# A change to a kernel

A Trainium2 kernel in Tile. Each change is traced through the code before it is run; then its result is given, and at the end why.

## The inputs

From the reference program:

~~~python
D_MODEL = 2048
BATCH = 1
SEQ = 256
DEPTH = 1
ATTN_HEADS = 16
ATTN_HEAD_DIM = D_MODEL // ATTN_HEADS
ATTN_WIDTH = ATTN_HEADS * ATTN_HEAD_DIM
DILATED_PATTERNS = ((128, 1), (512, 4), (2048, 16))
ATTN_BLOCK = 128
SSM_EXPAND = 2
SSM_INNER = SSM_EXPAND * D_MODEL
SSM_HEAD_DIM = 64
SSM_HEADS = SSM_INNER // SSM_HEAD_DIM
SSM_GROUPS = 8
SSM_STATE = 128
SSM_CONV = 4
SSM_CHUNK = 128
SSM_CONV_DIM = SSM_INNER + 2 * SSM_GROUPS * SSM_STATE
RMS_EPS = 1e-6
IN_SIZES = (ATTN_WIDTH, ATTN_WIDTH, ATTN_WIDTH, ATTN_WIDTH,
            SSM_INNER, SSM_CONV_DIM, SSM_HEADS, D_MODEL, D_MODEL)
N_IN = 4 * ATTN_WIDTH + SSM_INNER + SSM_CONV_DIM + SSM_HEADS + 2 * D_MODEL
kernel_name = 'hybrid_dilated_attn_ssd_block'
_drawn_inputs = setup_inputs
def setup_inputs(seed: int = 0) -> dict:
    key = jax.random.key(seed)
    ks = jax.random.split(key, 16)
    f32 = jnp.float32
    def dense(k, fan_in, fan_out):
        return jax.random.normal(k, (DEPTH, fan_in, fan_out), f32) * fan_in ** -0.5
    def gain(k, n):
        return 1.0 + 0.02 * jax.random.normal(k, (DEPTH, n), f32)
    x = jax.random.normal(ks[0], (BATCH, SEQ, D_MODEL), f32)
    norm_w = gain(ks[1], D_MODEL)
    w_in = dense(ks[2], D_MODEL, N_IN)
    conv_w = jax.random.normal(ks[3], (DEPTH, SSM_CONV, SSM_CONV_DIM), f32) * SSM_CONV ** -0.5
    conv_b = 0.01 * jax.random.normal(ks[4], (DEPTH, SSM_CONV_DIM), f32)
    u = jax.random.uniform(ks[5], (DEPTH, SSM_HEADS), f32)
    dt0 = jnp.exp(u * (math.log(0.1) - math.log(0.001)) + math.log(0.001))
    dt_bias = dt0 + jnp.log(-jnp.expm1(-dt0))
    a_log = jnp.log(jax.random.uniform(ks[6], (DEPTH, SSM_HEADS), f32, 1.0, 16.0))
    d_skip = gain(ks[7], SSM_HEADS)
    ssm_norm_w = gain(ks[8], SSM_INNER)
    w_attn_branch = dense(ks[9], ATTN_WIDTH, D_MODEL)
    w_ssm_branch = dense(ks[10], SSM_INNER, D_MODEL)
    w_out = dense(ks[11], D_MODEL, D_MODEL)
    final_norm_w = 1.0 + 0.02 * jax.random.normal(ks[12], (D_MODEL,), f32)
    return {'x': x, 'norm_w': norm_w, 'w_in': w_in, 'conv_w': conv_w, 'conv_b': conv_b,
            'dt_bias': dt_bias, 'a_log': a_log, 'd_skip': d_skip, 'ssm_norm_w': ssm_norm_w,
            'w_attn_branch': w_attn_branch, 'w_ssm_branch': w_ssm_branch, 'w_out': w_out,
            'final_norm_w': final_norm_w}
def setup_inputs(seed=0):
    import zlib
    import numpy as np
    out = dict(_drawn_inputs(seed))
    spreads = {}
    factors = {'norm_w': 3.446,
     'conv_b': 27.121,
     'd_skip': 64.0,
     'ssm_norm_w': 28.607,
     'final_norm_w': 8.424}
    for name, (base, spread) in spreads.items():
        noise = np.random.default_rng([zlib.crc32(name.encode()), seed]).standard_normal(out[name].shape)
        drawn = base * np.exp(spread * noise) if base else spread * noise
        out[name] = jnp.asarray(drawn.astype(out[name].dtype))
    for name, factor in factors.items():
        out[name] = (out[name] * factor).astype(out[name].dtype)
    return out
~~~

## The kernel

This version passes the check below. Parts that the changes do not touch are left out, as marked.

~~~python
from contextlib import ExitStack, nullcontext
import numpy as np
import concourse.bass as bass
import concourse.tile as tile
from concourse import mybir
from concourse._compat import with_exitstack
F32 = mybir.dt.float32
F32R = mybir.dt.float32r
AF = mybir.ActivationFunctionType
ALU = mybir.AluOpType
PSUM = bass.MemoryType.PSUM
P = 128
S = 256
D = 2048
NH = 16
INNER = 4096
GROUPS = 8
SH = 64
EPS = 1e-6
KT = D // P
UNIT = 1024
UK = 8
UB = 2
SCALE = float(P) ** -0.5
L_AHEAD = 120
M_AHEAD = 200
T_LAGS = 1, 1
W_BUFS, H_BUFS = 5, 4
N_WARM = 4
X_CUTS = ((0, 1), (1, 2), (2, 4), (4, 6), (6, 8), (8, 10))
N_FINE = 4
N_ACT_X = 1
DT_LAG, CB_LAG, TURN_LAG, GT_LAG, Y_LAG, S_LAG, M_LAG = 2, 5, 3, 2, 11, 2, 2
Y_AFTER = 0, 0
GS_BEFORE = {0: (0, 1), 4: (2,)}
A_ORDERS = {0: (0, 1, 2, 4, 3, 6, 5, 7), 2: (0, 2, 1, 4, 3, 6, 5, 7)}
V_ORDERS = {0: (0, 1, 2, 4, 3, 5, 6, 7), 2: (0, 2, 1, 4, 3, 5, 6, 7)}
G_ORDERS = {c: (0, 2, 1, 4, 3, 5, 6, 7) for c in (0, 2)}
O_LEFT = {0: {0: (0, 3), 4: (1, 5)}, 2: {}}
O_ORDERS = {0: (0, 1, 2, 4, 3, 6, 5, 7), 2: None}
RX_UNITS = {c: 16 + c for c in range(1, 8)}
NEG = -1.0e30
S_QUADS = {
    ("ssm", 0): (5, 7, 8, 10, 11, 13), ("ssm", 2): (3, 5, 7, 8, 10, 11, 13),
    ("v", 0): (2, 4, 5, 6), ("v", 2): (2, 4, 5, 6), ("ga", 0): (2, 4, 5, 6), ("ga", 2): (2, 4, 5, 6),
    ("attn", 0): (2, 4, 6), ("attn", 2): (2, 4, 6), ("out", 0): (3, 5), ("out", 2): (3, 5),
}
SX_Y = S_QUADS[("ssm", 2)]
Y_SPARE = {q: int(q in S_QUADS[("ssm", 0)] and q in S_QUADS[("ssm", 2)]) for q in SX_Y}
SX_X = (2, 4, 5, 6)
O_BEHIND = 7, 14, 15, 17
SUMS_ATT = [(t, q) for t in [(n, c) for n in ("ga", "attn", "out") for c in (0, 2)] for q in S_QUADS[t]]
ATT_QUADS = sorted({*S_QUADS[("attn", 0)], *S_QUADS[("attn", 2)]})
SUMS_SSM = [(t, q) for t in (("ssm", 0), ("ssm", 2), ("v", 0), ("v", 2)) for q in S_QUADS[t]]
SUM_UNITS = 2, 9, 16
LEFT_EVERY, ATT_EVERY = 11, 4
SUM_LAG = 3
OFF_Q, OFF_K, OFF_V, OFF_ZA = 0, D, 2 * D, 3 * D
OFF_ZS = 4 * D
OFF_X = OFF_ZS + INNER
OFF_B = OFF_X + INNER
OFF_C = OFF_B + GROUPS * P
OFF_DT = OFF_C + GROUPS * P
OFF_GA = OFF_DT + SH
OFF_GS = OFF_GA + D
def weight_plan():
    plan = []
    def cols(tag, src, off, n_kt):
        plan.append((tag, "a", src, off, n_kt, P))
    def rows(tag, src, off, n_kt):
        plan.append((tag, "b", src, off, n_kt, 512))
    def pair(tag, src, off, n_kt):
        plan.append((tag, "p", src, off, n_kt, 1024))
    plan.append((("first", 0), "m", "w_in", (OFF_B, OFF_C, OFF_X, OFF_ZS), KT, 512))
    plan.append((("dt", 0), "a", "w_in", OFF_DT, KT, SH))
    for g in range(GROUPS):
        for c in GS_BEFORE.get(g, ()):
            rows(("gs", c), "w_in", OFF_GS + c * 512, KT)
        if g > 0:
# ... lines 80 to 85 left out
    for c in (0, 2):
        pair(("ssm", c), "w_ssm_branch", c * 512, 2 * KT)
    for c in (0, 2):
        pair(("v", c), "w_in", OFF_V + c * 512, KT)
# ... lines 90 to 93 left out
    for c in (0, 2):
        pair(("ga", c), "w_in", OFF_GA + c * 512, KT)
    for c in (0, 2):
        pair(("attn", c), "w_attn_branch", c * 512, KT)
    for c in (0, 2):
        pair(("out", c), "w_out", c * 512, KT)
    return plan
PLAN = weight_plan()
FIRST = {}
N_UNITS = 0
# ... lines 104 to 106 left out
def lay_weights(mats):
    out = np.empty((N_UNITS, P, UNIT), np.float32)
    for tag, form, src, off, n_kt, w in PLAN:
        if form == "m":
            m = np.concatenate([mats[src][:, o : o + P] for o in off], axis=1)
        else:
            m = mats[src][:, off : off + w]
        uk = UNIT // w
        n = n_kt // uk
        if form == "p":
            m = m.reshape(n // 2, 2, P, 2, 512)
            for q in range(n // 2):
                f = FIRST[tag] + 2 * q
                if q in S_QUADS[tag]:
                    out[f] = np.concatenate([m[q, 0, :, 0], m[q, 1, :, 0]], axis=1)
                    out[f + 1] = np.concatenate([m[q, 0, :, 1], m[q, 1, :, 1]], axis=1)
                else:
                    out[f : f + 2] = m[q].reshape(2, P, UNIT)
            continue
        out[FIRST[tag] : FIRST[tag] + n] = m.reshape(n, uk, P, w).transpose(0, 2, 1, 3).reshape(n, P, UNIT)
    return out
N_PK = 16 + 4 * 48 + 48 + 32 + 32 + 2
def lay_params(norm_w, conv_w, conv_b, ssm_norm_w, d_skip, dt_bias, a_log):
    pk = np.zeros((P, N_PK), np.float32)
    pk[:, 0:16] = norm_w.reshape(16, P).T
    pk[:, 16:208] = conv_w.reshape(4, 48, P).transpose(2, 0, 1).reshape(P, 192)
    pk[:, 208:256] = conv_b.reshape(48, P).T
    pk[:, 256:288] = ssm_norm_w.reshape(32, P).T
    pk[:64, 288:320] = d_skip.reshape(32, 2)[:, 0][None, :]
    pk[64:, 288:320] = d_skip.reshape(32, 2)[:, 1][None, :]
    pk[:SH, 320] = dt_bias
    pk[:SH, 321] = a_log
    return pk
N_CST = 384 * 3 + 128 * 3
# ... lines 141 to 146 left out
    m2 = (dist >= 0) & (dist % 4 == 0)
# ... lines 148 to 160 left out
def hybrid_block(ctx: ExitStack, tc: tile.TileContext, wall, xt, x, pk_d, cst_d, fw_d, out):
# ... lines 162 to 164 left out
    lead = ctx.enter_context(tc.tile_pool(name="lead", bufs=1))
    big = ctx.enter_context(tc.tile_pool(name="big", bufs=1))
    stream = ctx.enter_context(tc.tile_pool(name="stream", bufs=4))
    cpool = ctx.enter_context(tc.tile_pool(name="const", bufs=1))
    dram = ctx.enter_context(tc.tile_pool(name="dram", bufs=1, space=bass.MemoryType.DRAM))
    ps = ctx.enter_context(tc.tile_pool(name="ps", bufs=1, space=PSUM))
    pk = lead.tile([P, N_PK], F32, name="pk", tag="pk")
    half = lead.tile([P, 2], F32, name="half", tag="half")
    a_neg = lead.tile([SH, 1], F32, name="a_neg", tag="a_neg")
    cw = lead.tile([P, 240], F32, name="cw", tag="cw")
    XT = big.tile([P, KT, 2 * S], F32R, name="XT", tag="xm")
    cst = cpool.tile([P, N_CST - 768], F32, name="cst", tag="cst")
# ... lines 177 to 182 left out
    def bank(tag, bufs, name):
        return ps.tile([P, 512], F32, name=name, tag=tag, bufs=bufs)
# ... lines 185 to 188 left out
    def behind_unit(n, f):
        on_unit.setdefault(n, []).append(f)
    def ring(name):
        return stream.tile([P, UNIT], F32, name=name, tag="w", bufs=W_BUFS)
    def spill(kept, key, name, src, shape):
        kept[key] = dram.tile([P, *shape], F32, name=name, tag=name)
        nc.sync.dma_start(kept[key], src)
    def sum_jobs(jobs, units, places):
        def get(tag, q, t, b11, behind):
            n = FIRST[tag] + 2 * q
            for dst, src in ((t, wall[n + 1]), (b11, wall[n, :, :512])):
                gp.tensor_copy(dst[:, 0:1], behind)
                nc.sync.dma_start(dst, src)
        def add(tag, q, t, b11, res, behind):
            gp.tensor_copy(res[:, 0:1], behind)
            ve.tensor_tensor(res[:, :512], t[:, :512], b11, ALU.subtract)
            ve.tensor_tensor(res[:, 512:], t[:, 512:], res[:, :512], ALU.subtract)
            spill(presum, (tag, q), f"t_{tag[0]}{tag[1]}_{q}", res, [UNIT])
# ... lines 207 to 210 left out
    def load(n, cuts=(0, UNIT)):
        if n not in loaded:
            loaded[n] = stream.tile([P, UNIT], F32, name=f"w{n}", tag="w", bufs=W_BUFS)
        for a, b in zip(cuts, cuts[1:]):
            nc.sync.dma_start(loaded[n][:, a:b], wall[n, :, a:b])
    def unit(n, shape):
# ... lines 217 to 219 left out
        h = stream.tile([P, UNIT], F32R, name=f"h{n}", tag="h", bufs=H_BUFS)
        l = stream.tile([P, UNIT], F32R, name=f"l{n}", tag="l", bufs=H_BUFS)
# ... lines 222 to 230 left out
    def split(src, hi, lo, scale=1.0):
        ac.activation(hi, src, AF.Copy, scale=scale)
        if isinstance(scale, float):
            ve.tensor_tensor(lo, src, hi.bitcast(F32), ALU.subtract)
        else:
            ve.scalar_tensor_tensor(lo, src, scale, hi.bitcast(F32), ALU.mult, ALU.subtract)
    def blocks(t, c):
        return [t[:, i, (c + j) * 512 : (c + j + 1) * 512] for i in range(2) for j in range(2)]
    def kt_of(t, kt):
        return t[kt // 8][:, kt % 8, :] if isinstance(t, list) else t[:, kt, :]
    def two_kts(t, q):
        t, q = (t[q // 4], q % 4) if isinstance(t, list) else (t, q)
        return t[:, 2 * q : 2 * q + 2, :]
    now = [0]
    due = []
    def after(ticks, f, inside=0):
        due.append((now[0] + ticks + inside / 2, f))
    def run_due(until):
        while True:
            ready = [d for d in due if d[0] <= until]
            if not ready:
                break
            d = min(ready, key=lambda e: e[0])
            due.remove(d)
            d[1]()
    def tick(final=False):
        now[0] += 1
        run_due(float("inf") if final else now[0])
    def gemm_a(tag, xs_of, acc=None):
        tick()
        name = f"{tag[0]}{tag[1]}"
# ... lines 262 to 272 left out
    def gemm_dt(src):
# ... lines 274 to 280 left out
        for u, tag in enumerate("hl"):
            hl = stream.tile([P, UNIT], F32R, name=f"{tag}{n}", tag=tag, bufs=H_BUFS)
# ... lines 283 to 293 left out
        return acc
    def project(tag, acc=None):
        return gemm_a(tag, lambda kt: XT[:, kt, :], acc)
    def gemm_first(tag, prepare, load_on):
        name = f"{tag[0]}{tag[1]}"
        accs = [bank("g", 4, f"ps_{name}_{j}") for j in range(4)]
        for u in range(KT // UB):
# ... lines 301 to 306 left out
            for kk in range(UB):
                kt = u * UB + kk
                m = kt_of(yT, kt)
                for j, acc in enumerate(accs):
                    js = slice(j * P, (j + 1) * P)
                    pe.matmul(acc, h[:, kk, js], m, start=(kt == 0), stop=False)
                    pe.matmul(acc[:, S:], l[:, kk, js], m[:, :S], start=False, stop=(kt == KT - 1))
        return accs
    def evac(acc, out_ap, name, scale=1.0):
        lo = ev.tile([P, S], F32, name=f"lo_{name}", tag="lo", bufs=2)
        ac.activation(lo, acc[:, S:], AF.Copy, scale=scale)
        if scale == 1.0:
            ve.tensor_tensor(out_ap, acc[:, :S], lo, ALU.add)
        else:
            ve.scalar_tensor_tensor(out_ap, acc[:, :S], scale, lo, ALU.mult, ALU.add)
    def th_tile(name):
        if ev is ssm_pool[0]:
            return ev.tile([P, S], F32, name=f"th_{name}", tag="th", bufs=2)
        return lead.tile([P, S], F32, name=f"th_{name}", tag="pk")
    def half_silu(h, out_ap, name):
        th = th_tile(name)
        ac.activation(th, h, AF.Tanh)
        ve.scalar_tensor_tensor(out_ap, th, 1.0, h, ALU.add, ALU.mult)
    def gemm_b(tag, x_of, acc="g"):
        name = f"{tag[0]}{tag[1]}"
        accs = [bank(acc, 4 if acc == "g" else 2, f"ps_{name}_{i}") for i in range(2)]
        for u in range(KT // UB):
            if u % 2 == 0:
                tick()
            h, l = unit(FIRST[tag] + u, (UB, 512))
            for kk in range(UB):
                kt = u * UB + kk
                x = x_of(kt)
                for i in range(2):
                    xh = x[:, i * P : (i + 1) * P]
                    xl = x[:, S + i * P : S + (i + 1) * P]
                    pe.matmul(accs[i], xh, h[:, kk], start=(kt == 0), stop=False)
                    pe.matmul(accs[i], xh, l[:, kk], start=False, stop=False)
                    pe.matmul(accs[i], xl, h[:, kk], start=False, stop=(kt == KT - 1))
        return accs
    def keep_left(key, x, spare, t):
        sx = t.bitcast(F32R).rearrange("p (e n s) -> p e n s", e=2, n=4)[:, :, spare:]
        turn_x(sx, t.rearrange("p (n m) -> p n m", n=2), x, spare)
        spill(lefts, key, f"sxd_{key[0]}{key[1]}", sx.bitcast(F32), [2, 4 - spare, P])
    def plain_unit(tag, q):
        return FIRST[tag] + 2 * max(n for n in range(q + 1) if n not in S_QUADS[tag])
    def new_sx(pool, bufs, spare, name):
        return pool.tile([P, 2, 4 - spare, P], F32R, name=f"sx_{name}", tag=f"sx{spare}", bufs=bufs)
    def fetch_left(kept, pool, bufs, key, x, spare, u):
        def get(behind):
            sx = new_sx(pool, bufs, spare, f"{key[0]}{key[1]}")
            gp.tensor_copy(sx[:, 0, 0, 0:1], behind)
            nc.sync.dma_start(sx.bitcast(F32), lefts[key])
            kept[key[1]] = left_parts(sx, x, spare)
        behind_unit(u, get)
    def left_parts(sx, x, spare):
        parts = [(sx[:, 0, n], sx[:, 1, n]) for n in range(4 - spare)]
        return [(x[:, 0, P:S], x[:, 0, S + P :])] + parts if spare else parts
    def turn_x(sx, temp, x, spare=0):
        a = temp[:, 0].rearrange("p (k i s) -> p k i s", k=2, i=2)
# ... lines 367 to 369 left out
        a11, a21, a12, a22 = a[:, 0, 0], a[:, 0, 1], a[:, 1, 0], a[:, 1, 1]
        ve.tensor_tensor(s[:, 0], a21, a22, ALU.add)
        ve.tensor_tensor(s[:, 1], a21, a11, ALU.subtract)
        ve.tensor_tensor(s[:, 2], s[:, 0], a11, ALU.subtract)
        ve.tensor_tensor(s[:, 3], a12, s[:, 2], ALU.subtract)
        if spare:
            split(s[:, 0], x[:, 0, P:S], x[:, 0, S + P :])
        split(s[:, spare:], sx[:, 0], sx[:, 1])
        return left_parts(sx, x, spare)
    def gemm_pair(tag, x_of, n_kt, sxs, swap, extra={}, close=1, order=None):
        name = f"{tag[0]}{tag[1]}"
        quads = S_QUADS[tag]
        n_q = n_kt // 2
        first = FIRST[tag]
        tags = ("g", "g", "g", "g"), ("m1", "m1", "m2", "m2")
        e_tags, p_tags = tags[::-1] if swap else tags
        def banks(ts, s):
            return [bank(t, 4 if t == "g" else 2, f"{s}_{name}_{n}") for n, t in enumerate(ts)]
        def triple(acc, xh, xl, h, l, start, stop):
            pe.matmul(acc, xh, h, start=start, stop=False)
            pe.matmul(acc, xh, l, start=False, stop=False)
            pe.matmul(acc, xl, h, start=False, stop=stop)
        es = banks(e_tags, "ps")
        prods = []
        order = order or range(n_q)
        seven = [q for q in order if q in quads]
        for at, q in enumerate(order):
            tick()
            for f in extra.get(q, ()):
                f()
            ks = [x_of(2 * q + k) for k in range(2)]
            a = [[(x[:, i * P : (i + 1) * P], x[:, S + i * P : S + (i + 1) * P]) for x in ks] for i in range(2)]
            n = first + 2 * q
            if q not in quads:
                ready = [] if at <= n_q - close else ready
                ready += [(a, k, *unit(n + k, (2, 512))) for k in range(2)]
                if n_q - close <= at < n_q - 1:
                    continue
                steps = [(e, i, c) for e in ready for i in range(2) for c in range(2)]
                if at == n_q - 1:
                    steps.sort(key=lambda s: s[1:])
                for e, i, c in steps:
                    ae, k, h, l = e
                    triple(
                        es[2 * i + c], *ae[i][k], h[:, c], l[:, c],
                        start=(at == 0 and k == 0), stop=(at == n_q - 1 and e is ready[-1]),
                    )
                continue
            if not prods:
                prods = banks(p_tags, "pp")
            made = (tag, q) in presum
            wa, wb = ring(f"wa{n}"), ring(f"wb{n}")
            nc.sync.dma_start(wa, wall[n])
            if made:
                wt = ring(f"wt{n}")
                nc.sync.dma_start(wt, presum[tag, q])
                nc.sync.dma_start(wb[:, 512:], wall[n + 1, :, 512:])
            else:
                wt = wb
                nc.sync.dma_start(wb, wall[n + 1])
            def hl(where, suffix, tags, bufs):
                return [
                    where.tile([P, UNIT], F32R, name=f"{t}{suffix}{n}", tag=t, bufs=bufs) for t in tags
                ]
            def part(src, h, l):
                ac.activation(h, src, AF.Copy)
                ve.tensor_tensor(l, src, h.bitcast(F32), ALU.subtract)
            two = lambda t: t.rearrange("p (k m) -> p k m", k=2)
            with tc.high_priority(L_AHEAD):
                if not made:
                    ve.tensor_tensor(wt[:, :512], wt[:, :512], wa[:, :512], ALU.subtract)
                ha, la = hl(stream, "a", "hl", H_BUFS)
                part(wa, ha, la)
                hc, lc = hl(stream, "c", "hl", H_BUFS)
                part(wb[:, 512:], hc[:, :512], lc[:, :512])
                if not made:
                    ve.tensor_tensor(wt[:, 512:], wt[:, 512:], wt[:, :512], ALU.subtract)
                t2 = wt[:, 512:].unsqueeze(1).to_broadcast([P, 2, 512])
                ve.tensor_tensor(two(wa), two(wa), t2, ALU.subtract)
                ht, lt = hl(mul, "t", ("ht", "lt"), 2)
                part(wt, ht, lt)
                hu, lu = hl(mul, "u", ("ht", "lt"), 2)
                part(wa, hu, lu)
            sx = sxs[q]
            lo, hi = slice(0, 512), slice(512, 1024)
            go, end = q == seven[0], q == seven[-1]
            for acc, x, h, l, cs, own in (
                (prods[0], a[0][0], ha, la, lo, True),
                (es[0], a[0][1], ha, la, hi, False),
                (es[1], sx[3], hc, lc, lo, False),
                (prods[1], sx[0], ht, lt, lo, True),
                (prods[2], sx[2], ht, lt, hi, True),
                (prods[3], sx[1], hu, lu, lo, True),
                (es[2], a[1][1], hu, lu, hi, False),
            ):
                triple(acc, *x, h[:, cs], l[:, cs], start=(own and go), stop=(own and end))
        return es, prods
    def fold(prods, dst):
        d11, d12, d21, d22 = dst
        p1, p5, p6, p7 = prods
        ac.activation(d11, p1, AF.Copy)
        ac.activation(d22, p5, AF.Copy)
        ve.tensor_tensor(d12, p6, d11, ALU.add)
        ve.tensor_tensor(d21, p7, d12, ALU.add)
        ve.tensor_tensor(d12, d12, d22, ALU.add)
        ve.tensor_tensor(d22, d21, d22, ALU.add)
    def gates(tag, th, src, scales=(0.5, 0.5)):
        accs = gemm_b(tag, lambda kt: kt_of(src, kt))
        for i in range(2):
            ac.activation(th[:, i, tag[1] * 512 : tag[1] * 512 + 512], accs[i], AF.Tanh, scale=scales[i])
    def rsqrt_rows(sums, n, name):
        var = lead.tile([P, 2], F32, name=f"var_{name}", tag="var", bufs=1)
        ve.tensor_scalar(var, sums, 1.0 / n, EPS, ALU.mult, ALU.add)
        r = lead.tile([P, 2], F32, name=f"r_{name}", tag="rr", bufs=1)
        gp.tensor_tensor(r, var, half, ALU.pow)
        hr = lead.tile([P, 2], F32, name=f"hr_{name}", tag="hr", bufs=1)
        ve.tensor_scalar(hr, r, 0.5, None, ALU.mult)
        return r, hr
    def spread(r, name):
        diag = ev.tile([P, S], F32, name=f"diag_{name}", tag="eh", bufs=2)
        rb = bank("m2", 2, f"rb_{name}")
        for i in range(2):
            ve.tensor_scalar(diag[:, i * P : (i + 1) * P], ident, r[:, i : i + 1], None, ALU.mult)
            pe.matmul(rb[:, i * P : (i + 1) * P], ones, diag[:, i * P : (i + 1) * P], start=True, stop=True)
        return rb
    xr = big.tile([P, KT, S], F32, name="xr", tag="yo1a")
    early = big.tile([P, 13, S], F32, name="early", tag="yo1b")
    dts, rx = early[:SH, :12, :], early[:, 12, :]
    def half_kts(name, tag):
        return big.tile([P, KT // 2, 2 * S], F32R, name=name, tag=tag)
    yT = [half_kts(f"yT{n}", f"yo0{n}") for n in "ab"]
    ssq = cpool.tile([P, 2, S], F32, name="ssq", tag="ssq")
    ve.memset(ssq, 0.0)
# ... lines 503 to 505 left out
    th_s = big.tile([P, 2, D], F32, name="th_s", tag="sgs")
    nc.sync.dma_start(pk[:, :KT], pk_d[:, :KT])
    for n, (a, b) in enumerate(X_CUTS):
        (nc.scalar if n < N_ACT_X else nc.sync).dma_start(xr[:, a:b, :], xt[:, a:b, :])
        if n < 2:
            load(0, (n * UNIT // 2, (n + 1) * UNIT // 2))
        elif n < 5:
            load(n - 1)
    ac.activation(a_neg, half[:SH, 0:1], AF.Exp)
    def split_x(kt):
        split(xr[:, kt], kt_of(yT, kt)[:, :S], kt_of(yT, kt)[:, S:], scale=pk[:, kt : kt + 1])
    def fetch(dst, src, behind):
        gp.tensor_copy(dst[:, 0:1], behind)
        nc.sync.dma_start(dst, src)
    def load_behind(n, behind):
        loaded[n] = ring(f"w{n}")
        fetch(loaded[n], wall[n], behind)
    behind_unit(0, lambda behind: load_behind(4, behind))
    def load_on(u):
        if u:
            load(u + 4)
        if u < 3:
            nc.sync.dma_start(xr[:, 2 * u + 10 : 2 * u + 12, :], xt[:, 2 * u + 10 : 2 * u + 12, :])
        if u == 3:
            nc.sync.dma_start(pk[:, KT:], pk_d[:, KT:])
    def x_block(n):
        return th_s[:, n // 2, n % 2 * D // 2 : (n % 2 + 1) * D // 2]
    def fetch_x(n, behind):
        fetch(x_block(n), x[n // 2 * P : (n // 2 + 1) * P, n % 2 * D // 2 : (n % 2 + 1) * D // 2], behind)
# ... lines 535 to 539 left out
    def later_rx(n):
        def copy(behind):
            rx_of[n] = rxs[:, n]
            gp.tensor_copy(rx_of[n][:, 0:1], behind)
            gp.tensor_copy(rx_of[n], rx)
        return copy
    def norm_x(c):
        cs = slice(2 * c, 2 * c + 2)
        r = rx_of.get(c, rx)
        ve.tensor_tensor(xr[:, cs], xr[:, cs], r.unsqueeze(1).to_broadcast([P, 2, S]), ALU.mult)
        for kt in range(2 * c, 2 * c + 2):
            split(xr[:, kt], XT[:, kt, :S], XT[:, kt, S:], scale=pk[:, kt : kt + 1])
    acum_d = dram.tile([SH, S], F32, name="acum_d", tag="acum_d")
    with tc.tile_pool(name="ssm", bufs=2) as sp:
        ev = sp
        ssm_pool.append(sp)
        for tag in ("lo", "eh", "th"):
            sp.tile([P, S], F32, name=f"first_{tag}", tag=tag, bufs=2)
        rxs = sp.tile([P, 12, S], F32, name="rxs", tag="gt", bufs=1)
        dtT = sp.tile([P, 2, SH], F32, name="dtT", tag="dtT", bufs=1)
        acT = sp.tile([P, 2, SH], F32, name="acT", tag="acT", bufs=1)
        crT = sp.tile([P, SH], F32, name="crT", tag="crT", bufs=1)
        part = sp.tile([P, 4], F32, name="part", tag="part", bufs=1)
        sums = sp.tile([P, 2], F32, name="sums", tag="sums", bufs=1)
        sp.tile([P, 16], F32, name="line_s", tag="line", bufs=1)
        def dt_sum(acc):
            hx, lx = dts[:, 6, :], dts[:, 7, :]
            ac.activation(hx, acc[:SH, S:], AF.Copy)
            ac.activation(lx, acc[SH:, :S], AF.Copy)
            ve.tensor_tensor(hx, acc[:SH, :S], hx, ALU.add)
            ve.tensor_tensor(hx, hx, lx, ALU.add)
        def dt_chain():
            used = []
            def tmp():
                used.append(0)
                return dts[:, len(used) - 1, :]
# ... lines 576 to 600 left out
        def dt_turn(dt, ac_t):
            tp = bank("m1", 2, "dt_tp")
            for i, src in enumerate((dt, ac_t)):
                for c in range(2):
                    o = (2 * i + c) * SH
                    pe.transpose(tp[:, o : o + SH], src[:, c * P : (c + 1) * P], ident[:SH, :SH])
            ve.tensor_copy(dtT, tp[:, 0:128].rearrange("p (c h) -> p c h", c=2))
            ve.tensor_copy(acT, tp[:, 128:256].rearrange("p (c h) -> p c h", c=2))
            lastb = bank("m2", 2, "lastb")
            pe.matmul(lastb[:, :SH], sel, acT[:, 0], start=True, stop=True)
            ve.tensor_tensor(crT, lastb[:, :SH], acT[:, 0], ALU.subtract)
        def collect(acc, name):
            raw = sp.tile([P, 260], F32, name=f"raw_{name}", tag="raw", bufs=3)
            gp.memset(raw[:, 0:4], 0.0)
            evac(acc, raw[:, 4:], name)
            return raw
        def conv(raw, ct, out_ap, name, late=False):
            if late:
                ve.tensor_tensor(raw[:, 4:], raw[:, 4:], rx_of[7], ALU.mult)
            h = ev.tile([P, S], F32, name=f"cv_{name}", tag="eh", bufs=2)
            ac.activation(h, raw[:, 4:], AF.Identity, scale=cw[:, 144 + ct : 145 + ct], bias=cw[:, 192 + ct : 193 + ct])
            for k in range(3):
                ve.scalar_tensor_tensor(
                    h, raw[:, 1 + k : 1 + k + S], cw[:, 48 * k + ct : 48 * k + ct + 1], h, ALU.mult, ALU.add
                )
            half_silu(h, out_ap, name)
        def make_cb(g, bt, ct_, cb):
            p = bank("m1", 2, f"cbp{g}")
            pe.matmul(p[:, :S], bt[:, :P], ct_, start=True, stop=True)
            pe.matmul(p[:, S : S + P], bt[:, P:], ct_[:, P:], start=True, stop=True)
            ve.tensor_tensor(cb, p[:, :384], mask3, ALU.mult)
        def decays(g, i, cb, state):
            if i == 0:
                state["gt"] = sp.tile([P, 8, 384], F32, name=f"gt{g}", tag="gt", bufs=1)
            t = 4 * g + i
            acb = sp.tile([P, 2, S], F32, name=f"acb{t}", tag="acb", bufs=1)
# ... lines 637 to 651 left out
        def turn(g, state):
            state["xdt"] = sp.tile([P, 2, 2, 4, 64], F32, name=f"xdt{g}", tag="xdt", bufs=1)
# ... lines 654 to 684 left out
        def gather(u, yp, xs, zs):
            if True:
                y1 = sp.tile([P, 2, S], F32, name=f"y1_{u}", tag="y1", bufs=1)
# ... lines 688 to 700 left out
        def new_group(g):
            return (
                sp.tile([P, S], F32, name=f"bt{g}", tag="bt", bufs=1),
                sp.tile([P, S], F32, name=f"ct{g}", tag="ct", bufs=1),
                sp.tile([P, 384], F32, name=f"cb{g}", tag="cb", bufs=2),
            )
        def new_pair(u, name):
            return sp.tile([P, 2, S], F32, name=f"{name}{u}", tag=name, bufs=4)
# ... lines 709 to 716 left out
        def find_r():
            for n in range(4):
                ac.activation(x_block(n), x_block(n), AF.Square, accum_out=part[:, n : n + 1])
            ve.tensor_tensor(sums, part[:, 0:4:2], part[:, 1:4:2], ALU.add)
            r, hr = rsqrt_rows(sums, D, "x")
            hr_x.extend(hr[:, i : i + 1] for i in range(2))
            ve.tensor_copy(rx, spread(r, "x")[:, :S])
            ve.tensor_scalar(cw, pk[:, 16:256], 0.5, None, ALU.mult)
        def finish_z0():
            ve.tensor_tensor(zh0, zh0, rx_of[7], ALU.mult)
            half_silu(zh0, zh0, "z0")
# ... lines 728 to 740 left out
        for c in GS_BEFORE[0]:
            gates(("gs", c), th_s, yT, hr_x)
        sums_at = big.tile([P, 4, UNIT], F32, name="sums_at", tag="yo1b")
        at = sums_at[:, 3]
# ... lines 745 to 749 left out
        def left_x(q, behind):
            gp.tensor_copy(at[:, 0:1], behind)
            keep_left(("x", q), two_kts(XT, q), 0, at)
        for n, q in enumerate(SX_X):
            behind_unit(begin + 3 + n * LEFT_EVERY, lambda behind, q=q: left_x(q, behind))
        for g in range(GROUPS):
            if g:
                for c in GS_BEFORE.get(g, ()):
                    gates(("gs", c), th_s, XT)
                group = new_group(g)
                conv(collect(project(("B", g)), f"B{g}"), 32 + g, group[0], f"B{g}")
                conv(collect(project(("C", g)), f"C{g}"), 40 + g, group[1], f"C{g}")
                after(CB_LAG, lambda a=(g, *group): make_cb(*a), 1)
            cb = group[2]
            state = {"xs": [first["xs"]], "zs": [first["zs"]]} if g == 0 else {"xs": [], "zs": []}
            for t in range(max(4 * g, 1), 4 * g + 4):
                u, i = divmod(t, 2)
# ... lines 767 to 769 left out
                if t % 4 == 3:
                    gate = 4 * len(GS_BEFORE.get(g + 1, ()))
                    after(TURN_LAG + gate * 3 // 4, lambda a=(g, state): turn(*a))
                    y_lag = Y_LAG + gate
                    for k in range(4):
                        after(GT_LAG + k if k < 3 else y_lag - 2, lambda a=(g, k, cb, state): decays(*a))
                    after(y_lag, lambda a=(g, state): scan(*a), 1)
                    for q in (2 * g, 2 * g + 1):
                        if q in SX_Y:
                            after(
                                y_lag + 2 + Y_AFTER[1] + q % 2 * 3,
                                lambda q=q, g=g: keep_left(
                                    ("y", q), two_kts(yT, q), Y_SPARE[q], at if g < 6 else ring(f"sxt_y{q}")
                                ),
                            )
# ... lines 785 to 788 left out
                zh = ev.tile([P, S], F32, name=f"zh{t}", tag="eh", bufs=2)
                evac(acc, zh, f"z{t}", scale=0.5)
                half_silu(zh, state["zs"][-1][:, i], f"z{t}")
        gates(("gs", 3), th_s, XT)
        tick(final=True)
    mul = ctx.enter_context(tc.tile_pool(name="mul", bufs=1))
    def scale_gate():
        tot = bank("m1", 2, "tot_y")
        for i in range(2):
            for n in range(2):
                pe.matmul(
                    tot[:, 2 * i : 2 * i + 2], ssq[:, n, i * P : (i + 1) * P], ones[:, 0:2],
                    start=(n == 0), stop=(n == 1),
                )
        _, hr = rsqrt_rows(tot[:, 0:4:2], INNER, "y")
        for i in range(2):
            ac.activation(th_s[:, i], th_s[:, i], AF.Identity, scale=hr[:, i : i + 1], bias=hr[:, i : i + 1])
    xk = ctx.enter_context(tc.tile_pool(name="xk", bufs=1))
    sx_of_x = {}
    for n, q in enumerate(SX_X[:1]):
        fetch_left(sx_of_x, xk, 1, ("x", q), two_kts(XT, q), 0, FIRST[("ssm", 2)] + 24 + 4 * n)
    with tc.tile_pool(name="xp", bufs=1) as xp:
        sxs = {}
        for q in SX_Y:
            fetch_left(sxs, xp, sum(s == Y_SPARE[q] for s in Y_SPARE.values()), ("y", q), two_kts(yT, q), Y_SPARE[q], plain_unit(("ssm", 0), q - 3 if q in S_QUADS[("ssm", 0)] else 12))
        for c in (0, 2):
            es, prods = gemm_pair(
                ("ssm", c), lambda kt: kt_of(yT, kt), 2 * KT, sxs, c == 2, {} if c else {2: [scale_gate]}
            )
            tmp = [mul.tile([P, UNIT], F32, name=f"tmp_{t}{c}", tag=t, bufs=2) for t in ("ht", "lt")]
            dst = [t[:, n * 512 : n * 512 + 512] for t in tmp for n in range(2)]
            fold(prods, dst)
            for d, e, g in zip(dst, es, blocks(th_s, c)):
                ve.tensor_tensor(d, e, d, ALU.add)
                ve.tensor_tensor(g, g, d, ALU.mult)
    def open_gate(c, es, prods):
        dst = blocks(th_a, c)
        fold(prods, dst)
        for d, e in zip(dst, es):
            ve.tensor_tensor(d, e, d, ALU.add)
            ac.activation(d, d, AF.Tanh, scale=0.5)
    vt = big.tile([P, 2, D], F32, name="vt", tag="yo1a")
    th_a = big.tile([P, 2, D], F32, name="th_a", tag="yo1b")
    xl = ctx.enter_context(tc.tile_pool(name="xl", bufs=1))
    dc = xl.tile([P, 768], F32, name="dc", tag="dc")
    dist_c, count_c = dc[:, :384], dc[:, 384:]
    behind_unit(FIRST[("v", 2)] + 1, lambda behind: fetch(dc, cst_d[:, :768], behind))
    if True:
        for n, q in enumerate(SX_X[1:]):
            fetch_left(sx_of_x, xl, len(SX_X) - 1, ("x", q), two_kts(XT, q), 0, FIRST[("v", 0)] + 1 + n)
        for c in (0, 2):
            es, prods = gemm_pair(("v", c), lambda kt: XT[:, kt, :], KT, sx_of_x, c == 2, order=V_ORDERS[c])
            dst = blocks(vt, c)
            fold(prods, dst)
            for d, e in zip(dst, es):
                ve.tensor_tensor(d, e, d, ALU.add)
    sx_of_o = {}
    with tc.tile_pool(name="att", bufs=2) as ap:
        ev = ap
        oaT = [half_kts("oaTa", "yo0a")]
        def scores(h, q, k, p):
            sps = bank("m1", 2, f"sps{h}")
            pe.matmul(sps[:, :P], q[:, :P], k[:, :P], start=True, stop=True)
            pe.matmul(sps[:, P:384], q[:, P:], k, start=True, stop=True)
            t = cpool.tile([P, 384], F32, name=f"t{h}", tag="ssq")
            slope = 2.0 ** (-8.0 * (h + 1) / NH)
            ve.scalar_tensor_tensor(t, dist_c, slope / SCALE, sps[:, :384], ALU.mult, ALU.add)
            st = ap.tile([P, 8], F32, name=f"st{h}", tag="st", bufs=1)
            parts = ((0, P), (P, 384))
            for i, (a, b) in enumerate(parts):
                ve.tensor_reduce(st[:, i : i + 1], t[:, a:b], mybir.AxisListType.X, ALU.max)
            ve.tensor_scalar(st[:, 2:4], st[:, 0:2], -SCALE, None, ALU.mult)
            for i, (a, b) in enumerate(parts):
                ac.activation(p[:, a:b], t[:, a:b], AF.Exp, scale=SCALE, bias=st[:, 2 + i : 3 + i])
# ... lines 863 to 868 left out
            for i, (a, b) in enumerate(parts):
                ve.tensor_scalar(p[:, a:b], p[:, a:b], st[:, 6 + i : 7 + i], None, ALU.mult)
        def turn_p(h, p, pT):
            tps = bank("m1", 2, f"ptp{h}")
            for i in range(3):
                pe.transpose(tps[:, i * P : (i + 1) * P], p[:, i * P : (i + 1) * P], ident)
            ac.activation(pT, tps[:, :384], AF.Copy)
        def mix(h, pT, za):
            ops = bank("m2", 2, f"ops{h}")
            o = za
            hs = slice(h * P, (h + 1) * P)
            pe.matmul(ops[:, :S], vt[:, 0, hs], pT[:, :S], start=True, stop=False)
            pe.matmul(ops[:, P:S], vt[:, 1, hs], pT[:, S:384], start=False, stop=True)
            ve.tensor_tensor(o, ops[:, :S], za, ALU.mult)
            if h == 8:
                oaT.append(half_kts("oaTb", "yo0b"))
            split(o, kt_of(oaT, h)[:, :S], kt_of(oaT, h)[:, S:])
            q = h // 2
            if h % 2 == 1 and q in ATT_QUADS:
                keep_left(("o", q), two_kts(oaT, q), 0, mul.tile([P, UNIT], F32, name=f"sxt_o{q}", tag="ht", bufs=2))
# ... lines 889 to 895 left out
        for h in range(NH):
            q, k = (ap.tile([P, S], F32, name=f"{n}T{h}", tag=f"{n}T", bufs=2) for n in "qk")
            for n, d in (("q", q), ("k", k)):
                evac(project((n, h)), d, f"{n}{h}")
            p = ap.tile([P, 384], F32, name=f"p{h}", tag="p", bufs=2)
            pT = ap.tile([P, 384], F32, name=f"pT{h}", tag="pT", bufs=1)
            za = ap.tile([P, S], F32, name=f"za{h}", tag="za", bufs=3)
            after(S_LAG + (6, 4, 2)[max(h - 13, 0)], lambda a=(h, pT, za): mix(*a))
            after(S_LAG + (3 if h < 15 else 1), lambda a=(h, p, pT): turn_p(*a))
            after(S_LAG + (h == 0), lambda a=(h, q, k, p): scores(*a))
            zh = ev.tile([P, S], F32, name=f"zah{h}", tag="eh", bufs=2)
            evac(project(("za", h)), zh, f"za{h}", scale=0.5)
            half_silu(zh, za, f"za{h}")
        for n, q in enumerate(ATT_QUADS):
            fetch_left(
                sx_of_o, xl if n else xk, max(1, n and len(SX_X) - 1), ("o", q), two_kts(oaT, q), 0, FIRST[("ga", 2)] + O_BEHIND[n]
            )
        for c in (0, 2):
            es, prods = gemm_pair(("ga", c), lambda kt: XT[:, kt, :], KT, sx_of_x, c == 2, order=G_ORDERS[c])
            open_gate(c, es, prods)
        tick(final=True)
    with tc.tile_pool(name="fin", bufs=2) as fp:
        fin = vt
        def turn_m(c, pair, b):
            tp = bank(b, 4 if b == "g" else 2, f"mtp{c}{pair}")
            for kk in range(2):
                for i in range(2):
                    o = c * 512 + (2 * pair + kk) * P
                    pe.transpose(tp[:, kk * S + i * P : kk * S + (i + 1) * P], th_s[:, i, o : o + P], ident)
            ks = slice(4 * c + 2 * pair, 4 * c + 2 * pair + 2)
            split(tp.rearrange("p (k s) -> p k s", k=2), mT[:, ks, :S], mT[:, ks, S:])
        def merge(c, i, acc):
            cs = slice(c * 512, (c + 1) * 512)
            ta, ts = th_a[:, i, cs], th_s[:, i, cs]
            ve.scalar_tensor_tensor(ta, ta, 1.0, acc, ALU.add, ALU.mult)
            ve.scalar_tensor_tensor(ts, ta, 0.5, ts, ALU.mult, ALU.add)
        def attend(c):
            es, prods = gemm_pair(("attn", c), lambda kt: kt_of(oaT, kt), KT, sx_of_o, c == 2, order=A_ORDERS[c])
            dst = blocks(vt, c)
            with tc.high_priority(M_AHEAD) if c else nullcontext():
                fold(prods, dst)
                for n in (0, 2, 1, 3):
                    ve.tensor_tensor(dst[n], es[n], dst[n], ALU.add)
                    merge(c + n % 2, n // 2, dst[n])
        attend(0)
        mT = big.tile([P, KT, 2 * S], F32R, name="mT", tag="xm")
        for n in range(4):
            after(T_LAGS[n // 2], lambda a=(n // 2, n % 2, "g"): turn_m(*a))
        attend(2)
        for n in range(4):
            after(M_LAG + 1 + n // 2, lambda a=(2 + n // 2, n % 2, ("m1", "m2")[n % 2]): turn_m(*a))
        for n in range(4):
            i, cs = n // 2, slice(n % 2 * UNIT, (n % 2 + 1) * UNIT)
            behind_unit(
                FIRST[("out", 0)] + (1, 3, 5, 8)[n],
                lambda behind, i=i, cs=cs: fetch(fin[:, i, cs], x[i * P : (i + 1) * P, cs], behind),
            )
        fw = big.tile([P, D], F32, name="fw", tag="yo0b")
        behind_unit(FIRST[("out", 0)] + 12, lambda behind: fetch(fw, fw_d.partition_broadcast(P), behind))
        fs = fp.tile([P, 2, 64], F32, name="fs", tag="fs", bufs=1)
        spare = big.tile([P, 8, 512], F32, name="spare", tag="yo0a")
        sxs = {}
        def left_m(n, q):
            both = int(q in S_QUADS[("out", 0)])
            sxs[q] = turn_x(new_sx(fp, 1 + both, both, f"m{q}"), spare[:, 4 + 2 * n : 6 + 2 * n], two_kts(mT, q), both)
        for c0 in (0, 2):
            es, prods = gemm_pair(
                ("out", c0), lambda kt: mT[:, kt, :], KT, sxs, c0 == 2,
                {q: [lambda a=a: left_m(*a)] for q, a in O_LEFT[c0].items()},
                2 if c0 else 1, O_ORDERS[c0],
            )
            fold(prods, [spare[:, n] for n in range(4)])
            for i in range(2):
                fc = fin[:, i, c0 * 512 : c0 * 512 + 1024]
                ve.tensor_tensor(fc, fc, spare[:, 2 * i : 2 * i + 2].rearrange("p n m -> p (n m)"), ALU.add)
            for i in range(2):
                f = fs[:, i, :8]
                for c, acc in zip((c0, c0 + 1), es[2 * i : 2 * i + 2]):
                    cs = slice(c * 512, (c + 1) * 512)
                    y = fp.tile([P, 512], F32, name=f"y{c}{i}", tag="y", bufs=2)
                    ve.tensor_tensor(y, fin[:, i, cs], acc, ALU.add)
                    ac.activation(acc, y, AF.Square, scale=float(D) ** -0.5, accum_out=f[:, c : c + 1])
                    ve.tensor_tensor(fin[:, i, cs], y, fw[:, cs], ALU.mult)
                    if c == 2:
                        gp.tensor_tensor(f[:, 4:5], f[:, 0:1], f[:, 1:2], ALU.add)
                        gp.tensor_tensor(f[:, 4:5], f[:, 4:5], f[:, 2:3], ALU.add)
                        gp.tensor_scalar(f[:, 5:6], f[:, 4:5], EPS, None, ALU.add)
                    if c == 3:
                        gp.tensor_tensor(f[:, 6:7], f[:, 3:4], f[:, 5:6], ALU.add)
                        gp.tensor_tensor(f[:, 7:8], f[:, 6:7], half[:, 0:1], ALU.pow)
        for i in range(2):
            r = fs[:, i, 7:8]
            for c in range(4):
                cs = slice(c * 512, (c + 1) * 512)
                if c == 0 or (c == 3 and i == 0):
                    ac.activation(fin[:, i, cs], fin[:, i, cs], AF.Copy, scale=r)
                else:
                    ve.tensor_scalar(fin[:, i, cs], fin[:, i, cs], r, None, ALU.mult)
                queue = nc.scalar if c % 2 == 0 else nc.sync
                queue.dma_start(out[i * P : (i + 1) * P, cs], fin[:, i, cs])
def kernel(x, norm_w, w_in, conv_w, conv_b, dt_bias, a_log, d_skip, ssm_norm_w,
           w_attn_branch, w_ssm_branch, w_out, final_norm_w):
# ... lines 998 to 1007 left out
    arrays = {
        "wall": lay_weights(mats),
        "xt": np.ascontiguousarray(x2.T.reshape(KT, P, S).transpose(1, 0, 2)),
        "x": x2,
# ... lines 1012 to 1016 left out
    args = [
        nc.dram_tensor(f"in_{n}", a.shape, mybir.dt.from_np(a.dtype), kind="ExternalInput").ap()
        for n, a in arrays.items()
    ]
    out = nc.dram_tensor("out_0", (S, D), F32, kind="ExternalOutput").ap()
# ... lines 1022 to 1026 left out
~~~

## The check

Each version is built for the chip and then run in the instruction-level simulator with its race detector on. The run must end, and the outputs must be finite and agree with the reference within bounds. A version can fail by a data race, a semaphore race, a deadlock, NaN or inf, wrong values, a read of memory that it has not written, or a refusal by the build. The simulator fills memory that was never written with NaN and refuses most reads of bytes that still belong to an earlier tile. Tile gives a tile its slot at its first write; tiles of one tag take their slots in the order in which the code first writes them, while other ready work may be reordered; a deadlock over slots is found when the kernel is built.

## Change 1, to the kernel above

~~~diff
--- before.py
+++ after.py
@@ -55,6 +55,8 @@
 SUM_UNITS = 2, 9, 16
 LEFT_EVERY, ATT_EVERY = 11, 4
 SUM_LAG = 3
+ROOM_SSM = 4
+GA_TICKS = 4
 OFF_Q, OFF_K, OFF_V, OFF_ZA = 0, D, 2 * D, 3 * D
 OFF_ZS = 4 * D
 OFF_X = OFF_ZS + INNER
@@ -376,7 +378,8 @@
             split(s[:, 0], x[:, 0, P:S], x[:, 0, S + P :])
         split(s[:, spare:], sx[:, 0], sx[:, 1])
         return left_parts(sx, x, spare)
-    def gemm_pair(tag, x_of, n_kt, sxs, swap, extra={}, close=1, order=None):
+    seats = {}
+    def gemm_pair(tag, x_of, n_kt, sxs, swap, extra={}, close=1, order=None, room={}):
         name = f"{tag[0]}{tag[1]}"
         quads = S_QUADS[tag]
         n_q = n_kt // 2
@@ -418,15 +421,22 @@
             if not prods:
                 prods = banks(p_tags, "pp")
             made = (tag, q) in presum
-            wa, wb = ring(f"wa{n}"), ring(f"wb{n}")
+            def place(kind):
+                if not room.get(kind):
+                    t = ring(f"{kind}{n}")
+                    return t[:, 512:] if kind == "wc" else t
+                seats[kind] = seats.get(kind, -1) + 1
+                return room[kind][seats[kind] % len(room[kind])]
+            wa = ring(f"wa{n}")
             nc.sync.dma_start(wa, wall[n])
             if made:
-                wt = ring(f"wt{n}")
+                wt, wc = place("wt"), place("wc")
                 nc.sync.dma_start(wt, presum[tag, q])
-                nc.sync.dma_start(wb[:, 512:], wall[n + 1, :, 512:])
+                nc.sync.dma_start(wc, wall[n + 1, :, 512:])
             else:
-                wt = wb
-                nc.sync.dma_start(wb, wall[n + 1])
+                wt = ring(f"wb{n}")
+                wc = wt[:, 512:]
+                nc.sync.dma_start(wt, wall[n + 1])
             def hl(where, suffix, tags, bufs):
                 return [
                     where.tile([P, UNIT], F32R, name=f"{t}{suffix}{n}", tag=t, bufs=bufs) for t in tags
@@ -441,7 +451,7 @@
                 ha, la = hl(stream, "a", "hl", H_BUFS)
                 part(wa, ha, la)
                 hc, lc = hl(stream, "c", "hl", H_BUFS)
-                part(wb[:, 512:], hc[:, :512], lc[:, :512])
+                part(wc, hc[:, :512], lc[:, :512])
                 if not made:
                     ve.tensor_tensor(wt[:, 512:], wt[:, 512:], wt[:, :512], ALU.subtract)
                 t2 = wt[:, 512:].unsqueeze(1).to_broadcast([P, 2, 512])
@@ -807,13 +817,21 @@
     sx_of_x = {}
     for n, q in enumerate(SX_X[:1]):
         fetch_left(sx_of_x, xk, 1, ("x", q), two_kts(XT, q), 0, FIRST[("ssm", 2)] + 24 + 4 * n)
+    def room_of(t, n_wt, n_wc):
+        t = t.rearrange("p (n m) -> p n m", m=512)
+        return {
+            "wt": [t[:, 2 * n : 2 * n + 2].rearrange("p n m -> p (n m)") for n in range(n_wt)],
+            "wc": [t[:, 2 * n_wt + n] for n in range(n_wc)],
+        }
     with tc.tile_pool(name="xp", bufs=1) as xp:
         sxs = {}
+        ssm_room = room_of(xp.tile([P, ROOM_SSM * 512], F32, name="room_s", tag="room"), 0, ROOM_SSM)
         for q in SX_Y:
             fetch_left(sxs, xp, sum(s == Y_SPARE[q] for s in Y_SPARE.values()), ("y", q), two_kts(yT, q), Y_SPARE[q], plain_unit(("ssm", 0), q - 3 if q in S_QUADS[("ssm", 0)] else 12))
         for c in (0, 2):
             es, prods = gemm_pair(
-                ("ssm", c), lambda kt: kt_of(yT, kt), 2 * KT, sxs, c == 2, {} if c else {2: [scale_gate]}
+                ("ssm", c), lambda kt: kt_of(yT, kt), 2 * KT, sxs, c == 2, {} if c else {2: [scale_gate]},
+                room=ssm_room,
             )
             tmp = [mul.tile([P, UNIT], F32, name=f"tmp_{t}{c}", tag=t, bufs=2) for t in ("ht", "lt")]
             dst = [t[:, n * 512 : n * 512 + 512] for t in tmp for n in range(2)]
@@ -833,11 +851,14 @@
     dc = xl.tile([P, 768], F32, name="dc", tag="dc")
     dist_c, count_c = dc[:, :384], dc[:, 384:]
     behind_unit(FIRST[("v", 2)] + 1, lambda behind: fetch(dc, cst_d[:, :768], behind))
+    room = room_of(big.tile([P, 6 * 512], F32, name="room_v", tag="yo0a"), 2, 2)
     if True:
         for n, q in enumerate(SX_X[1:]):
             fetch_left(sx_of_x, xl, len(SX_X) - 1, ("x", q), two_kts(XT, q), 0, FIRST[("v", 0)] + 1 + n)
         for c in (0, 2):
-            es, prods = gemm_pair(("v", c), lambda kt: XT[:, kt, :], KT, sx_of_x, c == 2, order=V_ORDERS[c])
+            es, prods = gemm_pair(
+                ("v", c), lambda kt: XT[:, kt, :], KT, sx_of_x, c == 2, order=V_ORDERS[c], room=room
+            )
             dst = blocks(vt, c)
             fold(prods, dst)
             for d, e in zip(dst, es):
@@ -910,12 +931,20 @@
             fetch_left(
                 sx_of_o, xl if n else xk, max(1, n and len(SX_X) - 1), ("o", q), two_kts(oaT, q), 0, FIRST[("ga", 2)] + O_BEHIND[n]
             )
+        room = {}
+        def room_g():
+            room.update(room_of(big.tile([P, 6 * 512], F32, name="room_g", tag="yo1a"), 2, 2))
+        after(GA_TICKS, room_g)
         for c in (0, 2):
-            es, prods = gemm_pair(("ga", c), lambda kt: XT[:, kt, :], KT, sx_of_x, c == 2, order=G_ORDERS[c])
+            es, prods = gemm_pair(
+                ("ga", c), lambda kt: XT[:, kt, :], KT, sx_of_x, c == 2, order=G_ORDERS[c], room=room
+            )
             open_gate(c, es, prods)
         tick(final=True)
     with tc.tile_pool(name="fin", bufs=2) as fp:
-        fin = vt
+        fin = big.tile([P, 2, D], F32, name="fin", tag="yo1a")
+        mT = big.tile([P, KT, 2 * S], F32R, name="mT", tag="xm")
+        room = room_of(mT[:, 10:].rearrange("p n m -> p (n m)").bitcast(F32), 2, 2)
         def turn_m(c, pair, b):
             tp = bank(b, 4 if b == "g" else 2, f"mtp{c}{pair}")
             for kk in range(2):
@@ -930,15 +959,16 @@
             ve.scalar_tensor_tensor(ta, ta, 1.0, acc, ALU.add, ALU.mult)
             ve.scalar_tensor_tensor(ts, ta, 0.5, ts, ALU.mult, ALU.add)
         def attend(c):
-            es, prods = gemm_pair(("attn", c), lambda kt: kt_of(oaT, kt), KT, sx_of_o, c == 2, order=A_ORDERS[c])
-            dst = blocks(vt, c)
+            es, prods = gemm_pair(
+                ("attn", c), lambda kt: kt_of(oaT, kt), KT, sx_of_o, c == 2, order=A_ORDERS[c], room=room
+            )
+            dst = blocks(fin, c)
             with tc.high_priority(M_AHEAD) if c else nullcontext():
                 fold(prods, dst)
                 for n in (0, 2, 1, 3):
                     ve.tensor_tensor(dst[n], es[n], dst[n], ALU.add)
                     merge(c + n % 2, n // 2, dst[n])
         attend(0)
-        mT = big.tile([P, KT, 2 * S], F32R, name="mT", tag="xm")
         for n in range(4):
             after(T_LAGS[n // 2], lambda a=(n // 2, n % 2, "g"): turn_m(*a))
         attend(2)
@@ -954,6 +984,7 @@
         behind_unit(FIRST[("out", 0)] + 12, lambda behind: fetch(fw, fw_d.partition_broadcast(P), behind))
         fs = fp.tile([P, 2, 64], F32, name="fs", tag="fs", bufs=1)
         spare = big.tile([P, 8, 512], F32, name="spare", tag="yo0a")
+        out_room = room_of(big.tile([P, 6 * 512], F32, name="room_o", tag="yo1b"), 2, 2)
         sxs = {}
         def left_m(n, q):
             both = int(q in S_QUADS[("out", 0)])
@@ -962,7 +993,7 @@
             es, prods = gemm_pair(
                 ("out", c0), lambda kt: mT[:, kt, :], KT, sxs, c0 == 2,
                 {q: [lambda a=a: left_m(*a)] for q, a in O_LEFT[c0].items()},
-                2 if c0 else 1, O_ORDERS[c0],
+                2 if c0 else 1, O_ORDERS[c0], out_room,
             )
             fold(prods, [spare[:, n] for n in range(4)])
             for i in range(2):
~~~

### Trace

1. The diff, hunk by hunk.
 - Constants `ROOM_SSM = 4` and `GA_TICKS = 4`.
 - `seats = {}` and a parameter `room={}` on `gemm_pair`.
 - The quad branch: `wa` stays in the ring. For made quads `wt` and `wc` come from `place`; otherwise `wt` is a ring tile and `wc = wt[:, 512:]`.
 - `part(wc, ...)` replaces `part(wb[:, 512:], ...)`.
 - `room_of`; an `xp` tile `room_s`, tag "room", 2048 floats.
 - `room_v` in tag "yo0a", 3072 floats, for v.
 - `room_g` in tag "yo1a", created by `after(GA_TICKS, room_g)`, for ga.
 - `fin` becomes a new "yo1a" tile instead of `vt`. `mT` ("xm") is created before `attend(0)`, and `room` is `mT[:, 10:]` as F32.
 - `attend` takes `room` and uses `blocks(fin, c)`.
 - `room_o` in tag "yo1b", passed to out as the ninth positional argument.

2. Names and shapes. `room_of(t, 2, 2)` gives wt seats at blocks 0-1 and 2-3, and wc seats at blocks 4 and 5: 6*512 = 3072 floats, the tile size. With n_wt = 0, `room["wt"]` is `[]`, so `not room.get("wt")` sends `wt` to the ring, and wc gets blocks 0..3 of 2048 floats. A wt seat is [P,1024] and a wc seat [P,512]; they match `presum[tag, q]` and `wall[n + 1, :, 512:]`. `mT[:, 10:]` is 6 kts of 512, again 3072. The out call passes extra, close, order, out_room in signature order. No index leaves its tile.

3. Does anything still read bytes that were never loaded? In the made branch the code reads all of `wa`, all of `wt` (`part(wt, ht, lt)` and `t2`), and `wc`. Each has a whole-extent DMA just before. The unmade branch loads the whole of `wt` from `wall[n + 1]`, and its upper half is read as `wc` before `ve.tensor_tensor(wt[:, 512:], ...)` rewrites it, as `wb` was. No reader of `wb` is left.

4. Seat rotation. `seats` starts at -1+1 = 0. In ssm 0 the quads 5, 7, 8, 10 take seats 0, 1, 2, 3, and 11 takes seat 0 again. The DMA into seat 0 overlaps quad 5's `part` reads of the same tile, so the write-after-read is tracked and waited for. With two seats (v), quads 2, 4, 5, 6 of v 0 alternate; the counter keeps running over calls but the modulo keeps it in range. A made seat is only read: the in-place subtract goes to `wa`.

5. Ring order with 5 slots. In ssm the quad takes `wa`, then `wt`; the DMAs are written in that same order. With an empty room it takes `wa`, `wt`, `wc`, and the DMAs to them come in the same order. The old version took three per quad too, so the ring's tag sees no more demand than before.

6. Space in the `xp` phase, since the growth is 8192 bytes. big: 32768 + 5*16384 = 114688. stream: 13*4096 = 53248. Printed const: 3072 + 2048 = 5120. Lead: about 2400. These come to about 175450. mul 16384, xk 4096, xp 6*3072 + 4096 = 22528, plus 8192: about 226650 in all, against 229376 for the active 224 KiB.

7. The Trainium skill gives about 208 KiB usable after descriptor scratch, and the old sum of about 218450 is already above 212992. Is the real limit close above that? The ssm phase, which is unchanged, answers: gt 12288, lo/eh/th 6144, raw 3120, acb 2048, xdt 4096, y1 2048, bt and ct 2048, cb 3072, two pair tags 16384, and dtT/acT/crT 1280, about 52500. With the base that is about 228000, without the left-out tiles. The new `xp` peak is below a peak that this allocator already accepts. The other rooms fit inside 16 KiB and 32 KiB tags.

8. `room_v` in "yo0a". Tag order is yTa, room_v, oaTa, spare. The first write is in v 0 at q=2, after all ssm reads of `yT` in program order. Could the sync DMA wait on a reader issued behind it? The readers of yTa are PE and Vector work of ssm, whose weight DMAs come earlier. oaTa is first written by the head mixes, after v 2. The order holds.

9. `room_g` in "yo1a" follows `vt`, which `mix` reads. Let N be the tick count when head 15 registers. Its `mix` is due at N+2+2 = N+4. The za projection then ticks to at least N+1, so `room_g` is due at N+5 or later. Head 14's mix is due at about N+3 and head 13's at N+2. Thus all `vt` reads are traced before `room_g` exists.

10. G order is (0,2,1,4,...). at=0 ticks N+2; q=2 ticks N+3 with `room` empty and uses the ring; q=1 ticks N+4 and runs mix 15. q=4 ticks N+5 and runs `room_g` before `place` looks. The argument and the closure share the same dict, and `room` is rebound only after ga. If the left-out part of `gemm_a` ticks more, `room_g` only moves later. The wait of room_g's first DMA on mix 15's matmuls has no path back to that DMA in the printed lines; 889-895 are not shown.

11. `fin` in "yo1a": its first write is `fold` in `attend(0)`, covering d11 to d22 before any read; `attend(2)` writes the rest. Nobody needs the contents of `vt` by then, since the mixes are done and `tick(final=True)` has run. The x fetches in out overwrite all four quarters after the merges, and wait for them.

12. `mT` early. Its first write is now a DMA in `attend(0)` at q=2, waiting for XT's last readers, the ga 2 matmuls. All are earlier in the code. `turn_m` during `attend(2)` writes kts 0..7, disjoint from the room's 10..15.

13. The other turns write kts 8..15 at ticks 3 and 4 of out 0, after the last room readers of attn 2 in code, on overlapping views of one tile. Out reads kts 8,9 at q=4, which is at=3, after the turns. Does a matmul meet leftover F32 weights? `split` rewrites kts 10..15 whole, both halves, before q=5, 6 or 7, and before `left_m(1, 5)`, which runs at q=4 after the tick's turns.

14. `room_o` in "yo1b" follows `th_a`. The last `th_a` access is `merge(3, 1, ...)` inside `attend(2)`, before `room_o` is created. Its first write is out 0's q=3, and the only other out quad is 5. No later reader of `th_a` is printed.

15. Engines and PSUM. Seats are SBUF, partitions start at 0, and are touched by sync DMA, ScalarE and VectorE as before. No bank or start flag changes. Presum reads from DRAM keep their spill dependency.

16. Weighing. No printed line shows a fault. The riskiest access is room_g's first DMA over `vt`, closed by N+5 against N+4. Next are the reuse of mT's upper kts and the 8 KiB in `xp`. Left-out lines (745-749, 889-895, part of `unit`) could hide another user of these tags. The forecast is a pass.

Verdict before the run: it passes the check (chance of passing: 88 in 100).

### Result

The version deadlocked.

~~~text
DeadlockException: Deadlock detected!
Tile mT_12218 (needed by I-12302, InstDMACopy from kernel.py::435) is waiting for a slot of tag 'xm' of pool 'big' (bufs=1); all of that tag's slots are held by XT_76.
Tile room_g_11657 (needed by I-11661, InstDMACopy from kernel.py::435) is waiting for a slot of tag 'yo1a' of pool 'big' (bufs=1); all of that tag's slots are held by vt_7772.
Tile room_o_12914 (needed by I-13126, InstDMACopy from kernel.py::435) is waiting for a slot of tag 'yo1b' of pool 'big' (bufs=1); all of that tag's slots are held by th_a_7773.
Tile ops15_11615 (needed by I-11616, InstMatmult from kernel.py::901) is waiting for a slot of tag 'm2' of pool 'ps' (bufs=2); all of that tag's slots are held by pp_ga0_2_11569, pp_ga0_3_11570.
Tile w399_11820 (needed by I-11821, InstDMACopy from kernel.py::217) is waiting for a slot of tag 'w' of pool 'stream' (bufs=5); all of that tag's slots are held by w391_11700, w392_11706, wa393_11658, wa395_11736, wa397_11778.
If the tiles on a line above must be live at the same time, raise bufs= for their tag or give some of them another tag.
  line 1053, in kernel: with tile.TileContext(nc, schedule_with_timeline_sim=True) as tc:
~~~

## Trying a fix

Step 10 orders the pieces of this loop, and steps 9 and 10 miss PSUM. room_g_11657 waits for vt_7772, which mix 15 still reads. ops15_11615 waits for tag m2, held by pp_ga0_2_11569 and pp_ga0_3_11570: quad 2 writes them before mix 15 runs, and only the fold after ga 0 frees them. That fold needs quad 4, whose DMA into room_g (beside wa393) closes the loop. GA_TICKS = 4 sets it off. The mT, room_o and w399 lines lie downstream.

The room must first be used after that fold. With N+1 at registration, ga 0 ticks N+2 to N+9 and ga 2 starts at N+10, so a lag of 9 opens it there. Ga 0 then uses the ring as its quad 2 already did, and no head's mix, PSUM tag or quad order moves.

~~~diff
--- before.py
+++ after.py
@@ -57,5 +57,5 @@
 SUM_LAG = 3
 ROOM_SSM = 4
-GA_TICKS = 4
+GA_TICKS = 9
 OFF_Q, OFF_K, OFF_V, OFF_ZA = 0, D, 2 * D, 3 * D
 OFF_ZS = 4 * D
~~~

Every weight load of ga 0 now avoids room_g, so ga 0 can finish, its fold frees both m2 banks, and ops15 precedes the ga 2 banks in tag order. Room_g's first DMA, in ga 2 at quad 2, then waits only for work that is ahead of it. Space does not grow, and three ring tiles per quad is the old demand. The remaining risk is a second loop or race around the mT or room_o seats; their waits point only backwards. Chance of passing: 86 in 100.

The patched version was refused by the build.

~~~text
DOES NOT COMPILE: [INTERNAL_ERROR] [NCC_INLA001] Unhandled exception with message: === BIR verification failed ===
Reason: Instruction output is consumed by FP32r matmult I-12949 but is not rounded to FP32r
Instruction: I-12308
Opcode: DMACopy
Instruction Source: (DMACopy: I-12308)Source Kernel "kernel:"File "kernel.py",line 435
Output index: 0
Argument AP:
Access Pattern: [[8192,128],[1,512]]
Offset: 7168
Memory Location: {mT_12224}@SB<0,3584>(128x32768)#Internal DebugInfo: <mT_12224||[128, 16, 512]>
[cut]
~~~

### A second try, on top of the first

The loop over room_g is gone, and a second fault that it hid now shows. I-12308 is a DMA of 512 floats per partition into mT_12224, and FP32r matmult I-12949 consumes mT. Offset 7168 is 14 * 512: the room begins at kt 10 and its first wc seat is block 4. mT is an F32R tile, and the change's line `room = room_of(mT[:, 10:]...)` lets raw F32 weights land in it. That `split` rewrites those kts before out reads them does not satisfy the build.

The attn seats need an F32 tile that no FP32r matmul reads. The columns of fin from 1024 on serve: both calls leave them idle until the fold of attn 2. They hold one wt and two wc seats. The other rooms are F32 tiles of their own.

~~~diff
--- before.py
+++ after.py
@@ -945,5 +945,5 @@
         fin = big.tile([P, 2, D], F32, name="fin", tag="yo1a")
         mT = big.tile([P, KT, 2 * S], F32R, name="mT", tag="xm")
-        room = room_of(mT[:, 10:].rearrange("p n m -> p (n m)").bitcast(F32), 2, 2)
+        room = {"wt": [fin[:, 0, UNIT:]], "wc": [fin[:, 1, UNIT : UNIT + 512], fin[:, 1, UNIT + 512 :]]}
         def turn_m(c, pair, b):
             tp = bank(b, 4 if b == "g" else 2, f"mtp{c}{pair}")
~~~

Only split now writes mT, so the refusal should go. Attn 0 folds into fin's columns below 1024, clear of the seats; attn 2 folds over them after its last quad has read them, and the x fetches come later. With one wt seat each DMA waits for the previous quad's part, work that needs no later load. Fin follows room_g in yo1a, so its first write waits for ga 2. The risk left is another fault that the build had not reached. Chance of passing: 85 in 100.

The patched version passed the check.

The run confirms both repairs together: ga 0 and ga 2 finish, and no raw weight lands in `mT`; the patched version was not run on a chip. The first patch alone never passed, and the build named one wc write, not the wt seats. "each DMA waits for the previous quad's part" holds for wt only, which `t2` also reads. The patch cures the faults, giving up ga 0's room and one wt seat of attn.

## Why change 1 failed

The deciding rule is that tiles of one tag get slots in the order of their first writes, and keep them until their last accesses, reads and writes alike, are done. The description of the check states the order; the message shows the holding, with `vt` still in its slot. Before the change the last head's mix waited for the same fold, but no ga operand needed the slot of `vt`.

The second rule is the build's: a tile that an FP32r matmul reads may not take raw F32 weights by a DMA from the kernel input `wall`. `mT` met it while `split` was its sole writer. A DMA as such is not barred: `nc.sync.dma_start(sx.bitcast(F32), lefts[key])` also fills an F32R tile and is accepted.

On a chip. The build stops while the instructions are being ordered, so no program exists and nothing reaches a chip.

The trace in hindsight. Step 10 went wrong: "The wait of room_g's first DMA on mix 15's matmuls has no path back to that DMA in the printed lines". It had the ticks right but never asked which bank `mix` needs. `ops = bank("m2", 2, f"ops{h}")` and `tags = ("g", "g", "g", "g"), ("m1", "m1", "m2", "m2")` were printed and answer it.

Step 9 treated "traced before `room_g` exists" as enough; being earlier in the code does not mean that the mix can run. Step 15's "No bank or start flag changes" was true but hid that an unchanged bank wait gained a new dependent. Step 16 named the right access and closed it with tick numbers alone; its "No printed line shows a fault" is false, since the lines that close the loop and the F32R tile lent as a room are all printed.

Step 13 asked "Does a matmul meet leftover F32 weights?" and answered for the values, which `split` does replace. It did not ask whether the build accepts an unrounded DMA into a tile that FP32r matmuls read; the first try's forecast passed over that too. Step 4 took every ssm quad as made, which the left-out part of `sum_jobs` would have to confirm; this has no bearing on the result.

To carry over. When operands of a running accumulation move into a slot that an older tile must release, follow that tile's last reader through every slot it needs itself, PSUM banks included, and check that none is held until the same accumulation ends. When a tile is lent out as scratch, check also that its matmuls' dtype allows the new writer.
